# A change to a kernel

A Trainium2 kernel in Tile for eight cores. Each change is traced through the code before it is run; then its result is given, and at the end why.

## The inputs

From the reference program:

~~~python
D_MODEL = 2048
BATCH = 1
SEQ = 1024
DEPTH = 1
MEM_LEN = 256
EPS = 1e-6
Q_BLOCK = 128
NEG_BIG = 1e9
MLA_HEADS = 8
MLA_NOPE = 128
MLA_ROPE = 64
MLA_V = 128
MLA_Q_RANK = 512
MLA_KV_RANK = 512
ROPE_THETA = 10000.0
NSA_HEADS = 4
NSA_DK = 192
NSA_DV = 128
CMP_LEN = 32
CMP_STRIDE = 16
SLC_LEN = 64
SLC_TOPN = 16
WIN = 512
MEM_HEADS = 4
MEM_DH = 128
MLA_WIDTH = MLA_HEADS * MLA_V
NSA_WIDTH = NSA_HEADS * NSA_DV
MEM_WIDTH = MEM_HEADS * MEM_DH
MIX_WIDTH = MLA_WIDTH + NSA_WIDTH + MEM_WIDTH
IN_SPLITS = (
    MLA_Q_RANK, MLA_KV_RANK, MLA_ROPE, MLA_WIDTH,
    NSA_HEADS * NSA_DK, NSA_DK, NSA_DV, NSA_DK, NSA_DV,
    NSA_DK, NSA_DV, 3 * NSA_HEADS, NSA_WIDTH,
    MEM_WIDTH, MEM_WIDTH,
)
D_IN = sum(IN_SPLITS)
kernel_name = "hybrid_mla_nsa_memory_block"
_drawn_inputs = setup_float32
def setup_float32(seed: int = 0) -> dict:
    key = jax.random.key(0)
    ks = jax.random.split(key, 20)
    def nrm(k, shape, scale):
        return jax.random.normal(k, shape, jnp.float32) * scale
    def gain(k, shape):
        return 1.0 + 0.01 * jax.random.normal(k, shape, jnp.float32)
    return {
        "x": nrm(ks[0], (BATCH, SEQ, D_MODEL), 1.0),
        "mem": nrm(ks[1], (BATCH, MEM_LEN, D_MODEL), 1.0),
        "norm_g": gain(ks[2], (DEPTH, D_MODEL)),
        "w_in": nrm(ks[3], (DEPTH, D_MODEL, D_IN), D_MODEL ** -0.5),
        "q_norm_g": gain(ks[4], (DEPTH, MLA_Q_RANK)),
        "w_uq": nrm(ks[5], (DEPTH, MLA_Q_RANK, MLA_HEADS * (MLA_NOPE + MLA_ROPE)), MLA_Q_RANK ** -0.5),
        "kv_norm_g": gain(ks[6], (DEPTH, MLA_KV_RANK)),
        "w_ukv": nrm(ks[7], (DEPTH, MLA_KV_RANK, MLA_HEADS * (MLA_NOPE + MLA_V)), MLA_KV_RANK ** -0.5),
        "cmp_pe_k": nrm(ks[8], (DEPTH, CMP_LEN, NSA_DK), 0.02),
        "cmp_pe_v": nrm(ks[9], (DEPTH, CMP_LEN, NSA_DV), 0.02),
        "cmp_w1k": nrm(ks[10], (DEPTH, CMP_LEN * NSA_DK, NSA_DK), (CMP_LEN * NSA_DK) ** -0.5),
        "cmp_w2k": nrm(ks[11], (DEPTH, NSA_DK, NSA_DK), NSA_DK ** -0.5),
        "cmp_w1v": nrm(ks[12], (DEPTH, CMP_LEN * NSA_DV, NSA_DV), (CMP_LEN * NSA_DV) ** -0.5),
        "cmp_w2v": nrm(ks[13], (DEPTH, NSA_DV, NSA_DV), NSA_DV ** -0.5),
        "mem_norm_g": gain(ks[14], (DEPTH, D_MODEL)),
        "w_mem_kv": nrm(ks[15], (DEPTH, D_MODEL, 2 * MEM_WIDTH), D_MODEL ** -0.5),
        "w_out": nrm(ks[16], (DEPTH, MIX_WIDTH, D_MODEL), MIX_WIDTH ** -0.5),
        "final_norm_g": gain(ks[17], (D_MODEL,)),
    }
def setup_float32(seed=0):
    import zlib
    import numpy as np
    out = dict(_drawn_inputs(seed))
    spreads = {}
    factors = {'norm_g': 8.0,
     'q_norm_g': 8.0,
     'kv_norm_g': 8.0,
     'cmp_pe_k': 8.0,
     'cmp_pe_v': 64.0,
     'cmp_w1k': 4.211,
     'cmp_w2k': 4.26,
     'mem_norm_g': 8.0,
     'final_norm_g': 31.896}
    for name, (base, spread) in spreads.items():
        noise = np.random.default_rng([zlib.crc32(name.encode()), seed]).standard_normal(out[name].shape)
        drawn = base * np.exp(spread * noise) if base else spread * noise
        out[name] = __import__('jax').numpy.asarray(drawn.astype(out[name].dtype))
    for name, factor in factors.items():
        out[name] = (out[name] * factor).astype(out[name].dtype)
    return out
def setup_inputs():
    return {k: jnp.asarray(v).astype(jnp.bfloat16) for k, v in setup_float32(0).items()}
~~~

## The kernel

This version passes the check below. Parts that the changes do not touch are left out, as marked.

~~~python
import numpy as np
import ml_dtypes
from contextlib import ExitStack
import concourse.bass as bass
import concourse.tile as tile
from concourse import mybir
from concourse.kernels.custom_comms.mesh import (
    tile_mesh_allgather_device,
    tile_mesh_alltoall_device,
)
F32 = mybir.dt.float32
F16 = mybir.dt.float16
BF16 = mybir.dt.bfloat16
ACT = mybir.ActivationFunctionType
ALU = mybir.AluOpType
AX = mybir.AxisListType
NEG = -1e30
GROUPS = [list(range(8))]
ALL = ("core_a", "core_b", "hbm")
OFF_LORA, OFF_KR, OFF_ZMLA, OFF_QN, OFF_KV = 0, 1024, 1088, 2112, 2880
OFF_G, OFF_ZN, OFF_QM, OFF_ZM = 3840, 3852, 4364, 4876
def input_shard_spec():
    return {
        "x": (None, ALL, None),
        "mem": (None, ALL, None),
        "w_mem_kv": (None, None, ALL),
        "cmp_w1k": (None, ALL, None),
        "cmp_w1v": (None, ALL, None),
        "cmp_pe_k": (None, ALL, None),
        "cmp_pe_v": (None, ALL, None),
        "w_uq": (None, None, ALL),
        "w_ukv": (None, None, ALL),
    }
def _tables():
    i = np.arange(128)[:, None]
    msk = np.zeros((2, 128, 1024), np.float32)
    vld = np.zeros((2, 128, 4), np.float32)
    for par in range(2):
# ... lines 39 to 49 left out
    sl = 2.0 ** (-8.0 * np.arange(1, 5) / 4)
# ... lines 51 to 61 left out
        msk=msk.astype(bf), vld=vld, dmask=dmask.astype(bf), ali=ali.astype(np.float16),
        cs=cs.astype(np.float16), id16=np.eye(128, dtype=np.float16), idbf=np.eye(128).astype(bf),
    )
def kernel(tc, ins, outs):
    ET = mybir.EngineType
    with tc.manual_schedule(engines={ET.PE, ET.SP}):
        _body(tc, ins, outs)
def _body(tc, ins, outs):
    nc = tc.nc
    out = outs[0]
    PE, DVE, SC, PL, SP = nc.tensor, nc.vector, nc.scalar, nc.gpsimd, nc.sync
    T = {k: nc.inline_tensor(v, name=f"tab_{k}") for k, v in _tables().items()}
    pid = nc.partition_id()
    par = pid % 2
    hd = pid // 2
    wv = ins["w_in"][0].rearrange("(p k) c -> p k c", k=16)
    NS = 192.0 ** -0.5
    es = ExitStack()
    with es:
        cst = es.enter_context(tc.tile_pool(name="cst", bufs=1))
        wk = es.enter_context(tc.tile_pool(name="wk", bufs=2))
        psA = es.enter_context(tc.tile_pool(name="psA", bufs=2, space=bass.MemoryType.PSUM))
        psT = es.enter_context(tc.tile_pool(name="psT", bufs=2, space=bass.MemoryType.PSUM))
        psC = es.enter_context(tc.tile_pool(name="psC", bufs=2, space=bass.MemoryType.PSUM))
        def A():
            return psA.tile([128, 1024], F32, name="A", tag="A")
        def TF():
            return psT.tile([128, 512], F32, name="T", tag="T")
        def TT():
            return TF()[:].bitcast(F16)
        def C():
            return psC.tile([128, 512], F32, name="C", tag="C")
        xs = cst.tile([128, 2048], BF16, name="xs")
        for h in range(2):
            SP.dma_start(xs[:, h * 1024 : h * 1024 + 1024], ins["x"][0, :, h * 1024 : h * 1024 + 1024])
        id16 = cst.tile([128, 128], F16, name="id16")
        SC.dma_start(id16[:], T["id16"][:])
        gx = cst.tile([128, 16], BF16, name="gx")
        SC.dma_start(gx[:], ins["norm_g"][0].rearrange("(p k) -> p k", k=16))
        gm = cst.tile([128, 16], BF16, name="gm")
        SC.dma_start(gm[:], ins["mem_norm_g"][0].rearrange("(p k) -> p k", k=16))
        mhalf = cst.tile([128, 16], F32, name="mhalf")
        PL.memset(mhalf[:], -0.5)
        st1c = tc.tile_pool(name="st1", bufs=1, side="right")
        s1 = st1c.__enter__()
        atc = tc.tile_pool(name="at", bufs=1)
        at = atc.__enter__()
        e0c = tc.tile_pool(name="e0", bufs=1)
        e0 = e0c.__enter__()
        xT = s1.tile([128, 4, 8, 16, 32], F16, name="xT")
        memT = e0.tile([128, 8, 16, 32], F16, name="memT")
        xts = e0.tile([128, 4, 16, 32], F16, name="xts")
        mts = e0.tile([128, 16, 32], F16, name="mts")
        mt0 = e0.tile([128, 16, 32], F16, name="mt0")
        ms = e0.tile([32, 2048], BF16, name="ms")
        wA = e0.tile([128, 16, 128], BF16, name="wA")
        wB = e0.tile([128, 16, 128], BF16, name="wB")
        wC = s1.tile([128, 16, 128], BF16, name="wC")
        wD = s1.tile([128, 16, 256], BF16, name="wD")
        wE = s1.tile([128, 16, 128], BF16, name="wE")
        wF = s1.tile([128, 16, 128], BF16, name="wF")
        wG = s1.tile([128, 16, 128], BF16, name="wG")
        wmk = e0.tile([128, 16, 128], BF16, name="wmk")
# ... lines 125 to 132 left out
        SP.dma_start(wB[:, :, 64:128], wv[:, :, bass.ds(ob, 64)])
        SP.dma_start(wA[:], wv[:, :, bass.ds(pid * 128 + OFF_LORA, 128)])
        def load(dst, src, on):
            d = SP.dma_start(dst, src)
            tc.add_manual_dep(
                d.ins, on.ins.name,
                mybir.DependencyInfo(mybir.DependencyClass.Sync, mybir.DependencyReason.DATA),
                reason="keeps this load behind the exchange queued before it",
            )
        def rstd_diag(src, p, nm):
            j1 = e0.tile([128, 1024], BF16, name="j1", tag="j1", bufs=1)
            j2 = e0.tile([128, 1024], BF16, name="j2", tag="j2", bufs=1)
            sa = cst.tile([128, 1], F32, name=f"sa{nm}")
            sb = cst.tile([128, 1], F32, name=f"sb{nm}")
            DVE.scalar_tensor_tensor(j2[0:p, :], src[:, 0:1024], 1.0, src[:, 0:1024], ALU.mult, ALU.mult, accum_out=sb[0:p, :])
            SC.activation(j1[0:p, :], src[:, 1024:2048], ACT.Square, accum_out=sa[0:p, :])
            DVE.tensor_scalar(sa[0:p, :], sa[0:p, :], sb[0:p, :], 2048e-6, ALU.add, ALU.add)
            r = cst.tile([128, 1], F32, name=f"r{nm}")
            PL.tensor_tensor(r[0:p, :], sa[0:p, :], mhalf[0:p, 0:1], ALU.pow)
            dg = cst.tile([128, 128], F16, name=f"dg{nm}")
            DVE.tensor_scalar(dg[0:p, 0:p], id16[0:p, 0:p], r[0:p, :], 2048.0 ** 0.5, ALU.mult, ALU.mult)
            return dg
        gxf = cst.tile([128, 16], F32, name="gxf")
        gmf = cst.tile([128, 16], F32, name="gmf")
# ... lines 157 to 164 left out
        def ev_dve(q, k0, k1):
            DVE.tensor_tensor(
                xts[:, :, 4 * q + k0 : 4 * q + k1, :],
                px[q][:, k0 * 128 : k1 * 128].rearrange("p (k c i) -> p c k i", c=4, i=32),
                gxf[:, 4 * q + k0 : 4 * q + k1].unsqueeze(1).unsqueeze(3).to_broadcast([128, 4, k1 - k0, 32]),
                ALU.mult,
            )
        def ev_act(q, k):
            SC.activation(xts[:, :, 4 * q + k, :], px[q][:, k * 128 : k * 128 + 128].rearrange("p (c i) -> p c i", c=4), ACT.Copy, scale=gxf[:, 4 * q + k : 4 * q + k + 1])
# ... lines 174 to 180 left out
        with tc.collective(replica_groups=GROUPS, shared_outs=[xT[:]], sems=4, stream="x") as cc:
# ... lines 182 to 201 left out
        w1kA = at.tile([128, 4, 192], BF16, name="w1kA")
        w1kB = at.tile([128, 2, 192], BF16, name="w1kB")
        w1v = at.tile([128, 4, 128], BF16, name="w1v")
        w1k = ins["cmp_w1k"][0].rearrange("(l d) c -> d l c", d=192)
        peA = at.tile([128, 4], BF16, name="peA")
        peB = at.tile([128, 2], BF16, name="peB")
        peV = at.tile([128, 4], BF16, name="peV")
        pk = ins["cmp_pe_k"][0].rearrange("l d -> d l")
        w2k0 = at.tile([128, 192], BF16, name="w2k0")
        w2k1 = at.tile([128, 192], BF16, name="w2k1")
        w2v = at.tile([128, 128], BF16, name="w2v")
        PL.memset(w2k1[0:64, :], 0.0)
        msk = at.tile([128, 1024], BF16, name="msk")
        vld = at.tile([128, 4], F32, name="vld")
        dmask = at.tile([128, 128], BF16, name="dmask")
        idbf = at.tile([128, 128], BF16, name="idbf")
        cs = at.tile([128, 1024], F16, name="cs")
        ali = T["ali"]
        ksB = at.tile([65, 1024], F16, name="ksB")
        kwB = at.tile([65, 1024], F16, name="kwB")
        kcmB = at.tile([65, 128], F16, name="kcmB")
        wuq_r = at.tile([128, 4, 192], BF16, name="wuq_r")
        wukv_r = at.tile([128, 4, 256], BF16, name="wukv_r")
        gqk = at.tile([128, 8], BF16, name="gqk")
        q1n = at.tile([128, 512], F16, name="q1n")
        q2n = at.tile([65, 512], F16, name="q2n")
        g4 = at.tile([128, 512], F16, name="g4")
        qm = at.tile([128, 512], F16, name="qm")
        def early_loads(on):
            load(w1kA[:], w1k[0:128], on)
            load(w1kB[0:64], w1k[128:192, 0:2, :], on)
            load(w1kB[64:128], w1k[128:192, 2:4, :], on)
            load(w1v[:], ins["cmp_w1v"][0].rearrange("(l d) c -> d l c", d=128), on)
            load(peA[:], pk[0:128], on)
            load(peB[0:64], pk[128:192, 0:2], on)
            load(peB[64:128], pk[128:192, 2:4], on)
            load(peV[:], ins["cmp_pe_v"][0].rearrange("l d -> d l"), on)
        def late_loads(on):
            load(msk[:], T["msk"][:].rearrange("a p c -> p a c")[:, bass.ds(par, 1), :].rearrange("p a c -> p (a c)"), on)
            load(idbf[:], T["idbf"][:], on)
            load(vld[:], T["vld"][:].rearrange("a p c -> p a c")[:, bass.ds(par, 1), :].rearrange("p a c -> p (a c)"), on)
            load(ksB[64:65, :], ali[bass.ds(hd, 1), 0:1024], on)
            load(kwB[64:65, :], ali[bass.ds(hd, 1), 0:1024], on)
            load(kcmB[64:65, :], ali[bass.ds(hd, 1), 1024:1152], on)
            load(wuq_r[:], ins["w_uq"][0].rearrange("(k p) c -> p k c", p=128), on)
            load(wukv_r[:], ins["w_ukv"][0].rearrange("(k p) c -> p k c", p=128), on)
            load(gqk[:, 0:4], ins["q_norm_g"][0].rearrange("(k p) -> p k", p=128), on)
            load(gqk[:, 4:8], ins["kv_norm_g"][0].rearrange("(k p) -> p k", p=128), on)
            load(w2k0[:], ins["cmp_w2k"][0, 0:128, :], on)
            load(w2k1[64:128, :], ins["cmp_w2k"][0, 128:192, :], on)
            load(w2v[:], ins["cmp_w2v"][0], on)
            load(cs[:], T["cs"][:], on)
            load(wG[:], wv[:, :, bass.ds(hd * 128 + OFF_ZM, 128)], on)
            load(wE[:], wv[:, :, bass.ds(hd * 128 + OFF_ZN, 128)], on)
            load(wC[:], wv[:, :, bass.ds(pid * 128 + OFF_ZMLA, 128)], on)
            load(dmask[:], T["dmask"][:], on)
        lora = cst.tile([128, 1024], F16, name="lora")
        ssq_s = cst.tile([128, 8], F32, name="ssq_s")
        kvs = cst.tile([128, 1024], F16, name="kvs")
        sq = e0.tile([128, 1024], BF16, name="sq", tag="sq", bufs=1)
        ones = cst.tile([128, 1], BF16, name="ones")
        PL.memset(ones[:], 1.0)
        def nat(t, c):
            return t[:, 0:1024].rearrange("p (r c i) -> p r c i", c=2, i=64)[:, :, c, :]
        def proj(w, c):
            ps = C()
            first = None
            if isinstance(c, int):
                for q in range(2):
                    for k in range(16):
                        i = PE.matmul(ps[:, q * 256 : q * 256 + 256], w[:, k, :], xT[:, 2 * c + q, :, k, :], start=(k == 0), stop=(k == 15))
                        first = first or i
            else:
                for k in range(16):
                    i = PE.matmul(ps[:], w[:, k, :], xT[:, bass.ds(par * 2, 2), :, k, :].rearrange("p q r i -> p r q i"), start=(k == 0), stop=(k == 15))
                    first = first or i
            return ps, first
        def nat(t, c):
            return t[:, 0:1024].rearrange("p (r c q i) -> p c r q i", c=2, q=2, i=32)[:, c]
        def psv(c):
            return c[:].rearrange("p (q r i) -> p r q i", q=2, i=32)
        c, t0 = proj(wB, 0)
        early_loads(t0)
        DVE.tensor_copy(nat(kvs, 0), psv(c))
        c, t1 = proj(wB, 1)
        PL.memset(wD[:, :, 192:256], 0.0)
# ... lines 288 to 291 left out
        kv_all = cst.tile([128, 8, 1024], F16, name="kv_all")
        tile_mesh_allgather_device(tc, kv_all[:], kvs[:], "R p f -> S p R f", replica_groups=GROUPS, stream="kv")
        c, t2 = proj(wA, 0)
        DVE.tensor_copy(nat(lora, 0), psv(c))
        SC.activation(nat(sq, 0), psv(c), ACT.Square)
        DVE.tensor_tensor(mts[:], mt0[:], gmf[:].unsqueeze(2).to_broadcast([128, 16, 32]), ALU.mult)
        tile_mesh_allgather_device(tc, memT[:].rearrange("p r k i -> p r (k i)"), mts[:].rearrange("p k i -> p (k i)"), "R p f -> S p R f", replica_groups=GROUPS, stream="m")
        c, t3 = proj(wA, 1)
        load(wF[:], wv[:, :, bass.ds(hd * 128 + OFF_QM, 128)], t3)
        load(wmk[:], ins["w_mem_kv"][0].rearrange("(p k) c -> p k c", k=16), t3)
        DVE.tensor_copy(nat(lora, 1), psv(c))
        SC.activation(nat(sq, 1), psv(c), ACT.Square)
        kvf = kv_all[:].rearrange("p r f -> p (r f)")
        kcB = at.tile([128, 1040], F16, name="kcB")
# ... lines 306 to 310 left out
        def add_pe(src, pe, n, nm):
            t = at.tile([128, n, 64], F16, name=f"cp{nm}")
            DVE.tensor_tensor(
                t[:, :, 0:63],
                src.rearrange("p (n l) -> p l n", l=16)[:, 0:n, :],
                pe.unsqueeze(2).to_broadcast([128, n, 63]),
                ALU.add,
            )
            return t
        cpA = add_pe(kvf[:, bass.ds(pid * 4, 1008)], peA[:], 4, "A")
        cpB = add_pe(kcB[:, bass.ds(pid * 4, 1008)], peB[:], 2, "B")
        cpV = add_pe(kvf[:, bass.ds(pid * 4 + 1024, 1008)], peV[:], 4, "V")
        c, t4 = proj(wD[:, :, 0:128], par)
        DVE.tensor_scalar(q1n[:], c[:], NS, None, ALU.mult)
# ... lines 325 to 328 left out
        lora_all = cst.tile([128, 8, 1024], F16, name="lora_all")
        ssq_all = cst.tile([128, 8, 8], F32, name="ssq_all")
        with tc.collective(replica_groups=GROUPS, shared_outs=[lora_all[:], ssq_all[:]], sems=2, stream="lo") as cc:
# ... lines 332 to 335 left out
        c, t5 = proj(wD[:, :, 128:256], par)
# ... lines 337 to 339 left out
        late_loads(t5)
        c = C()
        for m in range(3):
            if m < 2:
                mm = [(w1kA[:, l, 64 * m : 64 * m + 128], cpA[:, l, 0:63]) for l in range(4)]
                mm += [(w1kB[:, l, 64 * m : 64 * m + 128], cpB[:, l, 0:63]) for l in range(2)]
            else:
                mm = [(w1v[:, l, :], cpV[:, l, 0:63]) for l in range(4)]
            for i, (lh, rh) in enumerate(mm):
                PE.matmul(c[:, 64 * m : 64 * m + 63], lh, rh, start=(i == 0), stop=(i == len(mm) - 1))
        hp = at.tile([128, 192], F16, name="hp")
        PL.memset(hp[:], 0.0)
        DVE.tensor_copy(
            hp[:].rearrange("p (m n) -> p m n", n=64)[:, :, 0:63],
            c[:, 0:192].rearrange("p (m n) -> p m n", n=64)[:, :, 0:63],
        )
        hp_all = at.tile([128, 8, 192], F16, name="hp_all")
        tile_mesh_allgather_device(tc, hp_all[:], hp[:], "R p f -> S p R f", replica_groups=GROUPS, stream="cm")
# ... lines 358 to 362 left out
        kmv = cst.tile([128, 256], F16, name="kmv")
        SC.copy(kmv[:], c[:, 0:256])
        e0c.__exit__(None, None, None)
        at2c = tc.tile_pool(name="at2", bufs=1)
        at2 = at2c.__enter__()
        kmv_all = at2.tile([128, 8, 256], F16, name="kmv_all")
# ... lines 369 to 372 left out
        gate = at.tile([128, 4, 3], F32, name="gate")
# ... lines 374 to 377 left out
        def v_nat(src, nm):
            t = TT()
            for b in range(8):
                PE.transpose(t[:, b * 128 : (b + 1) * 128], src[:, b * 128 : (b + 1) * 128], id16[:])
            v = at2.tile([128, 8, 128], F16, name=nm)
            DVE.tensor_copy(v[:].rearrange("p a b -> p (a b)"), t[:])
            return v
        vs = v_nat(kv_all[:, 3, :], "vs")
        vw = v_nat(kv_all[:, 5, :], "vw")
        km = at.tile([128, 256], F16, name="km")
        DVE.tensor_copy(km[:], kmv_all[:, bass.ds(hd, 1), :].rearrange("p a f -> p (a f)"))
        vmT = at.tile([128, 256], F16, name="vmT")
        DVE.tensor_copy(vmT[:], kmv_all[:, bass.ds(hd + 4, 1), :].rearrange("p a f -> p (a f)"))
        t = TT()
        for b in range(2):
            PE.transpose(t[:, b * 128 : (b + 1) * 128], vmT[:, b * 128 : (b + 1) * 128], id16[:])
        vm = at.tile([128, 2, 128], F16, name="vm")
        SC.copy(vm[:].rearrange("p a b -> p (a b)"), t[:, 0:256])
        kcmA = at.tile([128, 128], F16, name="kcmA")
        vcm = at.tile([128, 128], F16, name="vcm")
        def finish_compression():
            hs = at.tile([128, 3, 64], F32, name="hs")
            DVE.reduce_sum(hs[:].rearrange("p m n -> p (m n)"), hp_all[:].rearrange("p r f -> p f r"), axis=AX.X)
            th = at.tile([128, 3, 64], F32, name="hth")
            SC.activation(th[:], hs[:], ACT.Tanh, scale=0.5)
            h = at.tile([128, 3, 128], F16, name="hk")
            PL.memset(h[:], 0.0)
            DVE.scalar_tensor_tensor(h[:, :, 0:63], th[:, :, 0:63], 1.0, hs[:, :, 0:63], ALU.add, ALU.mult)
            c = C()
            PE.matmul(c[:, 0:128], w2k0[:, 0:128], h[:, 0, :], start=True, stop=False)
            PE.matmul(c[:, 0:128], w2k1[:, 0:128], h[:, 1, :], start=False, stop=True)
            PE.matmul(c[:, 128:256], w2k0[:, 64:192], h[:, 0, :], start=True, stop=False)
            PE.matmul(c[:, 128:256], w2k1[:, 64:192], h[:, 1, :], start=False, stop=True)
            PE.matmul(c[:, 256:384], h[:, 2, :], w2v[:], start=True, stop=True)
            DVE.tensor_scalar(kcmA[:], c[:, 0:128], 0.5, None, ALU.mult)
            DVE.tensor_scalar(kcmB[0:64, :], c[64:128, 128:256], 0.5, None, ALU.mult)
            DVE.tensor_scalar(vcm[:], c[:, 256:384], 0.5, None, ALU.mult)
        z_mla = cst.tile([128, 1024], F16, name="z_mla")
        u_n = at2.tile([128, 512], F16, name="u_n")
        u_m = at2.tile([128, 512], F16, name="u_m")
        def f_z(w, dst, sel):
            def go():
                ps, _ = proj(w, sel)
                th = wk.tile([128, 512], F32, name="th", tag="th")
                SC.activation(th[:], ps[:], ACT.Tanh, scale=0.5)
                if isinstance(sel, int):
                    for q in range(2):
                        DVE.scalar_tensor_tensor(
                            dst[:].rearrange("p (r c i) -> p c r i", c=4, i=32)[:, 2 * sel + q],
                            th[:, q * 256 : q * 256 + 256].rearrange("p (r i) -> p r i", i=32), 1.0,
                            ps[:, q * 256 : q * 256 + 256].rearrange("p (r i) -> p r i", i=32),
                            ALU.add, ALU.mult,
                        )
                else:
                    DVE.scalar_tensor_tensor(dst[:], th[:], 1.0, ps[:], ALU.add, ALU.mult)
            return go
        q1 = at2.tile([128, 1024], F16, name="q1")
        q2 = at2.tile([65, 1024], F16, name="q2")
        k1 = at2.tile([128, 1024], F16, name="k1")
        k2 = at2.tile([65, 1024], F16, name="k2")
        v = at2.tile([128, 8, 128], F16, name="v")
        PL.memset(q2[64:65, :], 0.0)
        PL.memset(k2[64:65, :], 0.0)
        fr = at.tile([128, 16], F32, name="fr")
        Fb = [at2.tile([128, 1024], F16, name=f"Fb{i}") for i in range(2)]
        csq = at2.tile([128, 1024], F16, name="csq")
        def rope(dst, t):
            t2 = wk.tile([64, 512], F32, name="t2", tag="t2")
            SC.copy(t2[:], t[64:128, :])
            DVE.tensor_tensor(dst, t[0:64, :], t2[:], ALU.add)
        def f_kr():
            krt = at2.tile([128, 1024], F16, name="krt")
            SC.copy(krt[0:64, :], kv_all[64:128, 7, :])
            DVE.tensor_copy(krt[64:96, :], kv_all[96:128, 7, :])
            DVE.tensor_copy(krt[96:128, :], kv_all[64:96, 7, :])
            for hf in range(2):
                sl = slice(hf * 512, hf * 512 + 512)
                t = wk.tile([128, 512], F32, name="th", tag="th")
                DVE.tensor_tensor(t[:], krt[:, sl], cs[:, sl], ALU.mult)
                rope(k2[0:64, sl], t)
        fr16 = at.tile([128, 16], F16, name="fr16")
        gqkf = at.tile([128, 8], F32, name="gqkf")
        wuq = at.tile([128, 4, 256], F16, name="wuq")
        wukv = at.tile([128, 4, 256], F16, name="wukv")
        def f_wmla():
            DVE.tensor_copy(gqkf[:], gqk[:])
            for k in range(4):
                g = gqkf[:, k : k + 1]
                DVE.tensor_scalar(wuq[:, k, 0:192], wuq_r[:, k, :], g, None, ALU.mult)
                DVE.tensor_scalar(wuq[:, k, 192:224], wuq_r[:, k, 160:192], g, None, ALU.mult)
                DVE.tensor_scalar(wuq[:, k, 224:256], wuq_r[:, k, 128:160], g, None, ALU.mult)
                DVE.tensor_scalar(wukv[:, k, :], wukv_r[:, k, :], gqkf[:, 4 + k : 5 + k], None, ALU.mult)
        def f_stats():
            fs = at.tile([128, 16], F32, name="fs")
            st = ssq_all[:]
            for i in range(2):
                DVE.reduce_sum(fs[:, 8 * i : 8 * i + 8], st[:, 4 * i : 4 * i + 4, :].rearrange("p r b -> p b r"), axis=AX.X)
            DVE.tensor_scalar(fs[:], fs[:], 1.0 / 512, 1e-6, ALU.mult, ALU.add)
            PL.tensor_tensor(fr[:], fs[:], mhalf[:], ALU.pow)
            DVE.tensor_copy(fr16[:], fr[:])
        def f_F(i):
            def go():
                for hf in range(2):
                    c = C()
                    for b in range(4):
                        bb = 8 * i + 4 * hf + b
                        PE.matmul(c[:, b * 128 : (b + 1) * 128], fr16[:, bb : bb + 1].to_broadcast([128, 128]), id16[:], start=True, stop=True)
                    SC.copy(Fb[i][:, hf * 512 : hf * 512 + 512], c[:])
                if i == 0:
                    DVE.scalar_tensor_tensor(csq[:], cs[:], NS, Fb[0][:], ALU.mult, ALU.mult)
            return go
        def lin(w, k0, c0, sl):
            c = C()
            for k in range(4):
                PE.matmul(c[:], w[:, k, c0 : c0 + 128], lora_all[:, k0 + k, sl], start=(k == 0), stop=(k == 3))
            return c
        def f_q1(hf):
            def go():
                sl = slice(hf * 512, hf * 512 + 512)
                c = lin(wuq, 0, 0, sl)
                DVE.scalar_tensor_tensor(q1[:, sl], c[:], NS, Fb[0][:, sl], ALU.mult, ALU.mult)
            return go
        def f_q2(hf):
            def go():
                sl = slice(hf * 512, hf * 512 + 512)
                c = lin(wuq, 0, 128, sl)
                t = wk.tile([128, 512], F32, name="th", tag="th")
                DVE.tensor_tensor(t[:], c[:], csq[:, sl], ALU.mult)
                rope(q2[0:64, sl], t)
            return go
        def f_k1(hf):
            def go():
                sl = slice(hf * 512, hf * 512 + 512)
                c = lin(wukv, 4, 0, sl)
                DVE.tensor_tensor(k1[:, sl], c[:], Fb[1][:, sl], ALU.mult)
            return go
        def f_v(hf):
            def go():
                c = C()
                for b in range(4):
                    for k in range(4):
                        PE.matmul(c[:, b * 128 : (b + 1) * 128], lora_all[:, 4 + k, hf * 512 + b * 128 : hf * 512 + (b + 1) * 128], wukv[:, k, 128:256], start=(k == 0), stop=(k == 3))
                for b in range(4):
                    SC.activation(v[:, hf * 4 + b, :], c[:, b * 128 : (b + 1) * 128], ACT.Copy, scale=fr[:, 8 + hf * 4 + b : 9 + hf * 4 + b])
            return go
        o1 = at2.tile([128, 2, 8, 64], F16, name="o1")
        o2 = at2.tile([128, 8, 128], F16, name="o2")
        bal = {"d": 0.0, "a": 0.0}
        class Part:
            def __init__(s, pairs, n, masks, gate, vals, tgt):
                s.pairs, s.n, s.masks, s.gate, s.vals, s.tgt = pairs, n, masks, gate, vals, tgt
        class Target:
            def __init__(s, nparts, write):
                s.left, s.write, s.ps = nparts, write, None
                s.first = True
        class Unit:
            def __init__(s, parts):
                s.parts = parts
            def S(s):
                a = A()
                s.P = wk.tile([128, 1024], F16, name="P", tag="P", bufs=3)
                off = 0
                for p in s.parts:
                    p.off = off
                    off += p.n
                    c0 = p.off
                    while c0 < p.off + p.n:
                        c1 = min(p.off + p.n, (c0 // 512 + 1) * 512)
                        r0, r1 = c0 - p.off, c1 - p.off
                        ms = [(max(m, r0), min(m + mk.shape[1], r1), m, mk) for m, mk in p.masks if m < r1 and m + mk.shape[1] > r0]
                        for i, (lh, rh) in enumerate(p.pairs):
                            PE.matmul(a[:, c0:c1], lh, rh[:, r0:r1], start=(i == 0), stop=(i == len(p.pairs) - 1 and not ms))
                        for i, (b0, b1, m, mk) in enumerate(ms):
                            PE.matmul(a[:, p.off + b0 : p.off + b1], idbf[:], mk[:, b0 - m : b1 - m], start=False, stop=(i == len(ms) - 1))
                        c0 = c1
                for p in s.parts:
                    sl = slice(p.off, p.off + p.n)
                    m = wk.tile([128, 1], F32, name="m", tag="m", bufs=8)
                    p.sm = wk.tile([128, 1], F32, name="sm", tag="sm", bufs=12)
                    DVE.reduce_max(m[:], a[:, sl], axis=AX.X, negate=True)
                    SC.activation(s.P[:, sl], a[:, sl], ACT.Exp, bias=m[:], accum_out=p.sm[:])
                    bal["d"] += 0.1 + p.n / 960
                    bal["a"] += 0.2 + p.n / 1200
            def D(s):
                for p in s.parts:
                    r = wk.tile([128, 1], F32, name="rc", tag="rc", bufs=8)
                    DVE.tensor_scalar(p.sm[:], p.sm[:], 1e-20, None, ALU.add)
                    DVE.reciprocal(r[:], p.sm[:])
                    p.dg = wk.tile([128, 128], F16, name="dg", tag="dg", bufs=8)
                    if p.gate is None:
                        DVE.tensor_scalar(p.dg[:], id16[:], r[:], None, ALU.mult)
                    else:
                        DVE.tensor_scalar(p.dg[:], id16[:], r[:], p.gate, ALU.mult, ALU.mult)
                    bal["d"] += 0.3
            def X(s):
                s.pt = wk.tile([128, 1024], F16, name="pt", tag="pt", bufs=3)
# ... lines 574 to 586 left out
            def V(s):
                for p in s.parts:
# ... lines 589 to 592 left out
                    for b in range(nb):
                        last = tg.left == 1 and b == nb - 1
                        PE.matmul(tg.ps[:, 0:128], p.vals[b], s.pt[:, p.off + b * 128 : p.off + (b + 1) * 128], start=tg.first, stop=last)
                        tg.first = False
                    tg.left -= 1
                    if tg.left == 0:
                        tg.write(tg.ps)
                        bal["d"] += 0.2
        def w_o1(t, j, u):
            def go(ps):
                DVE.scalar_tensor_tensor(
                    o1[:, t, 2 * j : 2 * j + 2, :],
                    ps[:, 0:128].rearrange("p (a b) -> p a b", a=2), 0.5,
                    u[:, j * 128 : (j + 1) * 128].rearrange("p (a b) -> p a b", a=2),
                    ALU.mult, ALU.mult,
                )
            return go
        def w_o2(b):
            def go(ps):
                DVE.scalar_tensor_tensor(o2[:, b, :], ps[:, 0:128], 0.5, z_mla[:, b * 128 : (b + 1) * 128], ALU.mult, ALU.mult)
            return go
        units = []
        for j in range(4):
# ... lines 616 to 620 left out
            tn, tm = Target(3, w_o1(0, j, u_n)), Target(1, w_o1(1, j, u_m))
# ... lines 622 to 624 left out
            cmp_ = Part([(qa, kcmA[:]), (qb, kcmB[:])], 128, [(0, msk[:, 512 + 128 * j : 640 + 128 * j])], gate[:, j, 0:1], [vcm[:]], tn)
            mem_ = Part([(qm[:, j * 128 : (j + 1) * 128], km[:])], 256, [], None, [vm[:, 0, :], vm[:, 1, :]], tm)
            if j == 0:
                groups = [[slc, win, mem_], [cmp_]]
            elif j < 3:
                groups = [[slc, mem_], [win, cmp_]]
            else:
                groups = [[mem_], [slc], [win, cmp_]]
            units += [Unit(g) for g in groups]
# ... lines 634 to 637 left out
        fill = {i: [] for i in range(len(units) + 3)}
        fill[0] = [f_kr, f_wmla, f_stats, f_F(0), finish_compression]
        fill[1] = [f_q1(0), f_q2(0)]
        fill[2] = [f_z(wG, u_m, par)]
        fill[3] = [f_z(wE, u_n, par)]
        fill[4] = [f_F(1), f_k1(0), f_q1(1)]
        fill[5] = [f_z(wC, z_mla, 0)]
        fill[6] = [f_z(wC, z_mla, 1)]
        fill[7] = [f_v(0), f_k1(1), f_q2(1)]
        fill[8] = [f_v(1)]
        w_out = None
        r1 = cst.tile([128, 2, 8, 64], F16, name="r1")
        r2 = cst.tile([128, 8, 128], F16, name="r2")
        N = len(units)
        for i in range(N + 3):
# ... lines 653 to 658 left out
            if i == 6:
                st1c.__exit__(None, None, None)
                wop = es.enter_context(tc.tile_pool(name="wop", bufs=1, side="right"))
                w_out = wop.tile([128, 16, 2048], BF16, name="w_out")
# ... lines 663 to 675 left out
        fin = es.enter_context(tc.tile_pool(name="fin", bufs=1, reuse_waits="tile"))
        gf = fin.tile([128, 2048], BF16, name="gf")
        SP.dma_start(gf[:], ins["final_norm_g"][:].partition_broadcast(128))
        ps = [A(), A()]
        r1v = r1[:].rearrange("p t (h a) i -> p t h (a i)", a=2)
        y = fin.tile([128, 2048], F32, name="y")
        yg = fin.tile([128, 2048], F32, name="yg")
        yo = fin.tile([128, 2048], BF16, name="yo")
        ssy = fin.tile([128, 4], F32, name="ssy")
        def omm(kc, lh, n, start, stop):
            PE.matmul(ps[n // 2][:, (n % 2) * 512 : (n % 2) * 512 + 512], lh, w_out[:, kc, n * 512 : (n + 1) * 512], start=start, stop=stop)
        for i, (kc, lh) in enumerate([(8 + h, r1v[:, 0, h]) for h in range(4)] + [(12 + h, r1v[:, 1, h]) for h in range(4)]):
            for n in range(4):
                omm(kc, lh, n, i == 0, False)
        for n in range(4):
# ... lines 691 to 694 left out
            jk = wk.tile([128, 512], BF16, name="jk", tag="jk")
            SC.activation(jk[:], y[:, sl], ACT.Square, accum_out=ssy[:, n : n + 1])
            (PL if n < 3 else DVE).tensor_tensor(yg[:, sl], y[:, sl], gf[:, sl], ALU.mult)
        st = fin.tile([128, 1], F32, name="st")
        DVE.reduce_sum(st[:], ssy[:], axis=AX.X)
        DVE.tensor_scalar(st[:], st[:], 1.0 / 2048, 1e-6, ALU.mult, ALU.add)
        ry = fin.tile([128, 1], F32, name="ry")
# ... lines 702 to 704 left out
        every = fin.tile([128, 8, 2048], BF16, name="every")
        tile_mesh_allgather_device(tc, every[:], yo[:], "R p f -> S p R f", replica_groups=GROUPS, stream="f")
        for R in range(8):
            SP.dma_start(out[0, R * 128 : R * 128 + 128, :], every[:, R, :])
~~~

## The check

Each version is built for the chip and then run in the instruction-level simulator with its race detector on. The run must end, and the outputs must be finite and agree with the reference within bounds. A version can fail by a data race, a semaphore race, a deadlock, NaN or inf, wrong values, a read of memory that it has not written, or a refusal by the build. The simulator fills memory that was never written with NaN and refuses most reads of bytes that still belong to an earlier tile. Tile gives a tile its slot at its first write; tiles of one tag take their slots in the order in which the code first writes them, while other ready work may be reordered; a deadlock over slots is found when the kernel is built.

## Change 1, to the kernel above

~~~diff
--- before.py
+++ after.py
@@ -87,6 +87,10 @@
             return psA.tile([128, 1024], F32, name="A", tag="A")
         def TF():
             return psT.tile([128, 512], F32, name="T", tag="T")
+        def CT():
+            flip[0] ^= 1
+            return TF() if flip[0] else C()
+        flip = [0]
         def TT():
             return TF()[:].bitcast(F16)
         def C():
@@ -132,13 +136,14 @@
         SP.dma_start(wB[:, :, 0:64], wv[:, :, bass.ds(oa, 64)])
         SP.dma_start(wB[:, :, 64:128], wv[:, :, bass.ds(ob, 64)])
         SP.dma_start(wA[:], wv[:, :, bass.ds(pid * 128 + OFF_LORA, 128)])
+        def after(i, on):
+            tc.add_manual_dep(
+                i.ins, on.ins.name,
+                mybir.DependencyInfo(mybir.DependencyClass.Sync, mybir.DependencyReason.DATA),
+                reason="keeps the transfer this starts behind the exchange queued before it",
+            )
         def load(dst, src, on):
-            d = SP.dma_start(dst, src)
-            tc.add_manual_dep(
-                d.ins, on.ins.name,
-                mybir.DependencyInfo(mybir.DependencyClass.Sync, mybir.DependencyReason.DATA),
-                reason="keeps this load behind the exchange queued before it",
-            )
+            after(SP.dma_start(dst, src), on)
         def rstd_diag(src, p, nm):
             j1 = e0.tile([128, 1024], BF16, name="j1", tag="j1", bufs=1)
             j2 = e0.tile([128, 1024], BF16, name="j2", tag="j2", bufs=1)
@@ -227,7 +232,12 @@
         q2n = at.tile([65, 512], F16, name="q2n")
         g4 = at.tile([128, 512], F16, name="g4")
         qm = at.tile([128, 512], F16, name="qm")
-        def early_loads(on):
+        def loads_a(on):
+            load(wuq_r[:], ins["w_uq"][0].rearrange("(k p) c -> p k c", p=128), on)
+            load(wukv_r[:], ins["w_ukv"][0].rearrange("(k p) c -> p k c", p=128), on)
+            load(gqk[:, 0:4], ins["q_norm_g"][0].rearrange("(k p) -> p k", p=128), on)
+            load(gqk[:, 4:8], ins["kv_norm_g"][0].rearrange("(k p) -> p k", p=128), on)
+        def loads_b(on):
             load(w1kA[:], w1k[0:128], on)
             load(w1kB[0:64], w1k[128:192, 0:2, :], on)
             load(w1kB[64:128], w1k[128:192, 2:4, :], on)
@@ -236,17 +246,13 @@
             load(peB[0:64], pk[128:192, 0:2], on)
             load(peB[64:128], pk[128:192, 2:4], on)
             load(peV[:], ins["cmp_pe_v"][0].rearrange("l d -> d l"), on)
-        def late_loads(on):
             load(msk[:], T["msk"][:].rearrange("a p c -> p a c")[:, bass.ds(par, 1), :].rearrange("p a c -> p (a c)"), on)
             load(idbf[:], T["idbf"][:], on)
             load(vld[:], T["vld"][:].rearrange("a p c -> p a c")[:, bass.ds(par, 1), :].rearrange("p a c -> p (a c)"), on)
             load(ksB[64:65, :], ali[bass.ds(hd, 1), 0:1024], on)
             load(kwB[64:65, :], ali[bass.ds(hd, 1), 0:1024], on)
             load(kcmB[64:65, :], ali[bass.ds(hd, 1), 1024:1152], on)
-            load(wuq_r[:], ins["w_uq"][0].rearrange("(k p) c -> p k c", p=128), on)
-            load(wukv_r[:], ins["w_ukv"][0].rearrange("(k p) c -> p k c", p=128), on)
-            load(gqk[:, 0:4], ins["q_norm_g"][0].rearrange("(k p) -> p k", p=128), on)
-            load(gqk[:, 4:8], ins["kv_norm_g"][0].rearrange("(k p) -> p k", p=128), on)
+        def loads_c(on):
             load(w2k0[:], ins["cmp_w2k"][0, 0:128, :], on)
             load(w2k1[64:128, :], ins["cmp_w2k"][0, 128:192, :], on)
             load(w2v[:], ins["cmp_w2v"][0], on)
@@ -263,8 +269,9 @@
         PL.memset(ones[:], 1.0)
         def nat(t, c):
             return t[:, 0:1024].rearrange("p (r c i) -> p r c i", c=2, i=64)[:, :, c, :]
+        early = [True]
         def proj(w, c):
-            ps = C()
+            ps = (CT if early[0] else C)()
             first = None
             if isinstance(c, int):
                 for q in range(2):
@@ -281,7 +288,6 @@
         def psv(c):
             return c[:].rearrange("p (q r i) -> p r q i", q=2, i=32)
         c, t0 = proj(wB, 0)
-        early_loads(t0)
         DVE.tensor_copy(nat(kvs, 0), psv(c))
         c, t1 = proj(wB, 1)
         PL.memset(wD[:, :, 192:256], 0.0)
@@ -292,13 +298,15 @@
         kv_all = cst.tile([128, 8, 1024], F16, name="kv_all")
         tile_mesh_allgather_device(tc, kv_all[:], kvs[:], "R p f -> S p R f", replica_groups=GROUPS, stream="kv")
         c, t2 = proj(wA, 0)
-        DVE.tensor_copy(nat(lora, 0), psv(c))
+        ev = DVE.tensor_copy(nat(lora, 0), psv(c))
         SC.activation(nat(sq, 0), psv(c), ACT.Square)
-        DVE.tensor_tensor(mts[:], mt0[:], gmf[:].unsqueeze(2).to_broadcast([128, 16, 32]), ALU.mult)
+        mi = DVE.tensor_tensor(mts[:], mt0[:], gmf[:].unsqueeze(2).to_broadcast([128, 16, 32]), ALU.mult)
+        after(mi, ev)
         tile_mesh_allgather_device(tc, memT[:].rearrange("p r k i -> p r (k i)"), mts[:].rearrange("p k i -> p (k i)"), "R p f -> S p R f", replica_groups=GROUPS, stream="m")
         c, t3 = proj(wA, 1)
         load(wF[:], wv[:, :, bass.ds(hd * 128 + OFF_QM, 128)], t3)
         load(wmk[:], ins["w_mem_kv"][0].rearrange("(p k) c -> p k c", k=16), t3)
+        loads_a(t3)
         DVE.tensor_copy(nat(lora, 1), psv(c))
         SC.activation(nat(sq, 1), psv(c), ACT.Square)
         kvf = kv_all[:].rearrange("p r f -> p (r f)")
@@ -317,10 +325,8 @@
                 ALU.add,
             )
             return t
-        cpA = add_pe(kvf[:, bass.ds(pid * 4, 1008)], peA[:], 4, "A")
-        cpB = add_pe(kcB[:, bass.ds(pid * 4, 1008)], peB[:], 2, "B")
-        cpV = add_pe(kvf[:, bass.ds(pid * 4 + 1024, 1008)], peV[:], 4, "V")
         c, t4 = proj(wD[:, :, 0:128], par)
+        loads_b(t4)
         DVE.tensor_scalar(q1n[:], c[:], NS, None, ALU.mult)
         c = C()
         for j in range(8):
@@ -337,24 +343,7 @@
         PL.memset(q2n[64:65, :], 1.0)
         DVE.tensor_scalar(q2n[0:64, :], c[0:64, :], NS, None, ALU.mult)
         SC.copy(g4[:], c[:])
-        late_loads(t5)
-        c = C()
-        for m in range(3):
-            if m < 2:
-                mm = [(w1kA[:, l, 64 * m : 64 * m + 128], cpA[:, l, 0:63]) for l in range(4)]
-                mm += [(w1kB[:, l, 64 * m : 64 * m + 128], cpB[:, l, 0:63]) for l in range(2)]
-            else:
-                mm = [(w1v[:, l, :], cpV[:, l, 0:63]) for l in range(4)]
-            for i, (lh, rh) in enumerate(mm):
-                PE.matmul(c[:, 64 * m : 64 * m + 63], lh, rh, start=(i == 0), stop=(i == len(mm) - 1))
-        hp = at.tile([128, 192], F16, name="hp")
-        PL.memset(hp[:], 0.0)
-        DVE.tensor_copy(
-            hp[:].rearrange("p (m n) -> p m n", n=64)[:, :, 0:63],
-            c[:, 0:192].rearrange("p (m n) -> p m n", n=64)[:, :, 0:63],
-        )
-        hp_all = at.tile([128, 8, 192], F16, name="hp_all")
-        tile_mesh_allgather_device(tc, hp_all[:], hp[:], "R p f -> S p R f", replica_groups=GROUPS, stream="cm")
+        loads_c(t5)
         c, _ = proj(wF, par)
         DVE.tensor_scalar(qm[:], c[:], 128.0 ** -0.5, None, ALU.mult)
         c = C()
@@ -385,14 +374,36 @@
         vs = v_nat(kv_all[:, 3, :], "vs")
         vw = v_nat(kv_all[:, 5, :], "vw")
         km = at.tile([128, 256], F16, name="km")
-        DVE.tensor_copy(km[:], kmv_all[:, bass.ds(hd, 1), :].rearrange("p a f -> p (a f)"))
         vmT = at.tile([128, 256], F16, name="vmT")
-        DVE.tensor_copy(vmT[:], kmv_all[:, bass.ds(hd + 4, 1), :].rearrange("p a f -> p (a f)"))
-        t = TT()
-        for b in range(2):
-            PE.transpose(t[:, b * 128 : (b + 1) * 128], vmT[:, b * 128 : (b + 1) * 128], id16[:])
         vm = at.tile([128, 2, 128], F16, name="vm")
-        SC.copy(vm[:].rearrange("p a b -> p (a b)"), t[:, 0:256])
+        def mem_kv():
+            DVE.tensor_copy(km[:], kmv_all[:, bass.ds(hd, 1), :].rearrange("p a f -> p (a f)"))
+            DVE.tensor_copy(vmT[:], kmv_all[:, bass.ds(hd + 4, 1), :].rearrange("p a f -> p (a f)"))
+            t = TT()
+            for b in range(2):
+                PE.transpose(t[:, b * 128 : (b + 1) * 128], vmT[:, b * 128 : (b + 1) * 128], id16[:])
+            SC.copy(vm[:].rearrange("p a b -> p (a b)"), t[:, 0:256])
+        hp = at.tile([128, 192], F16, name="hp")
+        hp_all = at.tile([128, 8, 192], F16, name="hp_all")
+        PL.memset(hp[:], 0.0)
+        def partial_compression():
+            cpA = add_pe(kvf[:, bass.ds(pid * 4, 1008)], peA[:], 4, "A")
+            cpB = add_pe(kcB[:, bass.ds(pid * 4, 1008)], peB[:], 2, "B")
+            cpV = add_pe(kvf[:, bass.ds(pid * 4 + 1024, 1008)], peV[:], 4, "V")
+            c = C()
+            for m in range(3):
+                if m < 2:
+                    mm = [(w1kA[:, l, 64 * m : 64 * m + 128], cpA[:, l, 0:63]) for l in range(4)]
+                    mm += [(w1kB[:, l, 64 * m : 64 * m + 128], cpB[:, l, 0:63]) for l in range(2)]
+                else:
+                    mm = [(w1v[:, l, :], cpV[:, l, 0:63]) for l in range(4)]
+                for i, (lh, rh) in enumerate(mm):
+                    PE.matmul(c[:, 64 * m : 64 * m + 63], lh, rh, start=(i == 0), stop=(i == len(mm) - 1))
+            DVE.tensor_copy(
+                hp[:].rearrange("p (m n) -> p m n", n=64)[:, :, 0:63],
+                c[:, 0:192].rearrange("p (m n) -> p m n", n=64)[:, :, 0:63],
+            )
+            tile_mesh_allgather_device(tc, hp_all[:], hp[:], "R p f -> S p R f", replica_groups=GROUPS, stream="cm")
         kcmA = at.tile([128, 128], F16, name="kcmA")
         vcm = at.tile([128, 128], F16, name="vcm")
         def finish_compression():
@@ -478,7 +489,7 @@
         def f_F(i):
             def go():
                 for hf in range(2):
-                    c = C()
+                    c = CT()
                     for b in range(4):
                         bb = 8 * i + 4 * hf + b
                         PE.matmul(c[:, b * 128 : (b + 1) * 128], fr16[:, bb : bb + 1].to_broadcast([128, 128]), id16[:], start=True, stop=True)
@@ -487,7 +498,7 @@
                     DVE.scalar_tensor_tensor(csq[:], cs[:], NS, Fb[0][:], ALU.mult, ALU.mult)
             return go
         def lin(w, k0, c0, sl):
-            c = C()
+            c = CT()
             for k in range(4):
                 PE.matmul(c[:], w[:, k, c0 : c0 + 128], lora_all[:, k0 + k, sl], start=(k == 0), stop=(k == 3))
             return c
@@ -513,7 +524,7 @@
             return go
         def f_v(hf):
             def go():
-                c = C()
+                c = CT()
                 for b in range(4):
                     for k in range(4):
                         PE.matmul(c[:, b * 128 : (b + 1) * 128], lora_all[:, 4 + k, hf * 512 + b * 128 : hf * 512 + (b + 1) * 128], wukv[:, k, 128:256], start=(k == 0), stop=(k == 3))
@@ -524,12 +535,13 @@
         o2 = at2.tile([128, 8, 128], F16, name="o2")
         bal = {"d": 0.0, "a": 0.0}
         class Part:
-            def __init__(s, pairs, n, masks, gate, vals, tgt):
-                s.pairs, s.n, s.masks, s.gate, s.vals, s.tgt = pairs, n, masks, gate, vals, tgt
+            def __init__(s, pairs, n, masks, gate, vals, tgt, col=0):
+                s.pairs, s.n, s.masks, s.gate, s.vals, s.tgt, s.col = pairs, n, masks, gate, vals, tgt, col
         class Target:
-            def __init__(s, nparts, write):
-                s.left, s.write, s.ps = nparts, write, None
-                s.first = True
+            def __init__(s, nparts, write, cols=1):
+                s.left = [nparts] * cols
+                s.seen = [False] * cols
+                s.write, s.ps = write, None
         class Unit:
             def __init__(s, parts):
                 s.parts = parts
@@ -591,60 +603,66 @@
                         tg.ps = C()
                     nb = p.n // 128
                     for b in range(nb):
-                        last = tg.left == 1 and b == nb - 1
-                        PE.matmul(tg.ps[:, 0:128], p.vals[b], s.pt[:, p.off + b * 128 : p.off + (b + 1) * 128], start=tg.first, stop=last)
-                        tg.first = False
-                    tg.left -= 1
-                    if tg.left == 0:
+                        last = tg.left[p.col] == 1 and b == nb - 1
+                        PE.matmul(
+                            tg.ps[:, p.col * 128 : p.col * 128 + 128], p.vals[b], s.pt[:, p.off + b * 128 : p.off + (b + 1) * 128],
+                            start=not tg.seen[p.col], stop=last,
+                        )
+                        tg.seen[p.col] = True
+                    tg.left[p.col] -= 1
+                    if not any(tg.left):
                         tg.write(tg.ps)
                         bal["d"] += 0.2
-        def w_o1(t, j, u):
+        o1a = at2.tile([128, 512], F16, name="o1a")
+        def w_sw(j):
             def go(ps):
-                DVE.scalar_tensor_tensor(
-                    o1[:, t, 2 * j : 2 * j + 2, :],
-                    ps[:, 0:128].rearrange("p (a b) -> p a b", a=2), 0.5,
-                    u[:, j * 128 : (j + 1) * 128].rearrange("p (a b) -> p a b", a=2),
-                    ALU.mult, ALU.mult,
-                )
+                sl = slice(j * 128, (j + 1) * 128)
+                DVE.scalar_tensor_tensor(o1a[:, sl], ps[:, 0:128], 0.5, u_n[:, sl], ALU.mult, ALU.mult)
             return go
+        def w_cmp(ps):
+            t = wk.tile([128, 512], F16, name="oc", tag="oc", bufs=1)
+            DVE.scalar_tensor_tensor(t[:], ps[:], 0.5, u_n[:], ALU.mult, ALU.mult)
+            DVE.tensor_tensor(o1[:, 0].rearrange("p s i -> p (s i)"), t[:], o1a[:], ALU.add)
+        def w_mem(ps):
+            DVE.scalar_tensor_tensor(o1[:, 1].rearrange("p s i -> p (s i)"), ps[:], 0.5, u_m[:], ALU.mult, ALU.mult)
         def w_o2(b):
             def go(ps):
                 DVE.scalar_tensor_tensor(o2[:, b, :], ps[:, 0:128], 0.5, z_mla[:, b * 128 : (b + 1) * 128], ALU.mult, ALU.mult)
             return go
         units = []
+        t_cmp, t_mem = Target(1, w_cmp, 4), Target(1, w_mem, 4)
+        cmps, mems = [], []
         for j in range(4):
             qa = q1n[:, j * 128 : (j + 1) * 128]
             qb = q2n[:, j * 128 : (j + 1) * 128]
             nk = (2 * j + 2) * 128
             lo = max(0, 2 * j - 4) * 128
             nw = nk - lo
-            tn, tm = Target(3, w_o1(0, j, u_n)), Target(1, w_o1(1, j, u_m))
+            tn = Target(2, w_sw(j))
             mks = [(nw - 256, msk[:, 0:256])] + ([(0, msk[:, 256:512])] if j >= 2 else [])
             slc = Part([(qa, ksA), (qb, ksB[:])], nk, [(nk - 256, msk[:, 0:256])], gate[:, j, 1:2], [vs[:, b, :] for b in range(8)], tn)
             win = Part([(qa, kwA[:, lo:nk]), (qb, kwB[:, lo:nk])], nw, mks, gate[:, j, 2:3], [vw[:, lo // 128 + b, :] for b in range(nw // 128)], tn)
-            cmp_ = Part([(qa, kcmA[:]), (qb, kcmB[:])], 128, [(0, msk[:, 512 + 128 * j : 640 + 128 * j])], gate[:, j, 0:1], [vcm[:]], tn)
-            mem_ = Part([(qm[:, j * 128 : (j + 1) * 128], km[:])], 256, [], None, [vm[:, 0, :], vm[:, 1, :]], tm)
-            if j == 0:
-                groups = [[slc, win, mem_], [cmp_]]
-            elif j < 3:
-                groups = [[slc, mem_], [win, cmp_]]
-            else:
-                groups = [[mem_], [slc], [win, cmp_]]
-            units += [Unit(g) for g in groups]
+            cmps.append(Part([(qa, kcmA[:]), (qb, kcmB[:])], 128, [(0, msk[:, 512 + 128 * j : 640 + 128 * j])], gate[:, j, 0:1], [vcm[:]], t_cmp, j))
+            mems.append(Part([(qm[:, j * 128 : (j + 1) * 128], km[:])], 256, [], None, [vm[:, 0, :], vm[:, 1, :]], t_mem, j))
+            units += [Unit([slc, win])] if j < 2 else [Unit([slc]), Unit([win])]
+        units += [Unit(mems), Unit(cmps)]
         n_nsa = len(units)
         for b in range(8):
             n = (b + 1) * 128
             units.append(Unit([Part([(q1[:, b * 128 : n], k1[:]), (q2[:, b * 128 : n], k2[:])], n, [(n - 128, dmask[:])], None, [v[:, i, :] for i in range(8)], Target(1, w_o2(b)))]))
         fill = {i: [] for i in range(len(units) + 3)}
-        fill[0] = [f_kr, f_wmla, f_stats, f_F(0), finish_compression]
-        fill[1] = [f_q1(0), f_q2(0)]
-        fill[2] = [f_z(wG, u_m, par)]
-        fill[3] = [f_z(wE, u_n, par)]
-        fill[4] = [f_F(1), f_k1(0), f_q1(1)]
-        fill[5] = [f_z(wC, z_mla, 0)]
-        fill[6] = [f_z(wC, z_mla, 1)]
-        fill[7] = [f_v(0), f_k1(1), f_q2(1)]
-        fill[8] = [f_v(1)]
+        f_kr()
+        f_wmla()
+        f_stats()
+        partial_compression()
+        for f in (f_F(0), f_F(1), f_q1(0), f_q2(0), f_k1(0), f_v(0), f_q1(1), f_q2(1), f_k1(1), f_v(1)):
+            f()
+        early[0] = False
+        fill[0] = [mem_kv]
+        fill[1] = [finish_compression, f_z(wG, u_m, par)]
+        fill[2] = [f_z(wE, u_n, par)]
+        fill[3] = [f_z(wC, z_mla, 0)]
+        fill[4] = [f_z(wC, z_mla, 1)]
         w_out = None
         r1 = cst.tile([128, 2, 8, 64], F16, name="r1")
         r2 = cst.tile([128, 8, 128], F16, name="r2")
@@ -656,7 +674,7 @@
                 units[i].S()
             for f in fill.get(i, []):
                 f()
-            if i == 6:
+            if i == 4:
                 st1c.__exit__(None, None, None)
                 wop = es.enter_context(tc.tile_pool(name="wop", bufs=1, side="right"))
                 w_out = wop.tile([128, 16, 2048], BF16, name="w_out")
~~~

### Trace

1. The hunks, in the diff's order.
 - `CT()` and `flip`: alternate between psT tag T and psC tag C.
 - `after`: the manual dependency, taken out of `load`.
 - `loads_a`, `loads_b`, `loads_c`: the same loads regrouped, now on t3, t4 and t5.
 - `early` and `proj`: `CT` until the flag falls.
 - `early_loads(t0)` removed; `after(mi, ev)` added; `loads_a(t3)` and `loads_b(t4)` added.
 - `cpA`, `cpB`, `cpV`, the `hp` matmuls and the "cm" gather move into `partial_compression`; the `km`/`vm` work moves into `mem_kv`.
 - `f_F`, `lin`, `f_v`: `CT`.
 - `Part.col`, and `Target` with `cols`: one PSUM tile holds up to four column groups.
 - `o1a` (at2), `oc` (wk, bufs=1), `w_sw`, `w_cmp`, `w_mem`.
 - Units regrouped: 8 NSA units where there were 9. `fill` is shortened; `st1c` closes at i == 4.

2. PSUM shape: does a T tile serve where C served? `TF()` and `C()` both give [128, 512] F32, one 2 KiB bank. A holds 2×2 banks, T 2, C 2, so 8 in all, unchanged. `CT` names `C` before its def, but its first call comes after it. Closed.

3. Could the alternation form a slot cycle? PE is in program order. `proj(wB, 0)` takes T, `proj(wB, 1)` C, `proj(wA, 0)` T, and so on. Each tile's readers are DVE or SC copies, traced directly behind it. The third T waits only for readers of the first, which need no later PE work. In the moved run, `f_F(0)` takes two tiles, each drained by `SC.copy(Fb[i]...)`; `f_q2(0)` drains through `csq`, written after both halves of `Fb[0]`. No reader waits for a later tile.

4. Do the regrouped loads arrive ahead of their users, with SP in program order? `wuq_r`, `wukv_r`, `gqk` wait for t3 and feed `f_wmla`. `w1kA`, `w1kB`, `w1v`, the `pe` tiles and `msk` wait for t4; their users are in `partial_compression` and the units. `cs`, `w2k0`, `wG`, `wE`, `wC` wait for t5; `f_kr` is traced long after. Between t3 and t5 the printed PE lines read none of the destinations still queued, so SP stalled on t4 or t5 holds back nothing that PE needs to reach it. Every former load is still present: 8 early and 18 late become 4+14+8.

5. `after(mi, ev)`: both are DVE instructions and `ev` is traced first. `ev` needs the `wA` projection; that projection does not need `mts` or `memT`. The added edge has no return path.

6. Moved compression: who writes `hp` before the gather? `PL.memset(hp[:], 0.0)` fills all 192 columns, and `tensor_copy` overwrites 0:63 of each 64. The cp tiles leave column 63 unwritten, but the matmuls read `cpA[:, l, 0:63]`. `kvf` and `kcB` are made earlier. `finish_compression` in fill[1] comes after the call; its `hp_all` comes from the gather. `add_pe` writes into `at` while `at2` is open, as `fs` and `hs` also do. These tiles keep their own space in `at`.

7. Moved MLA work, in order: `f_wmla` writes `wuq`; `f_stats` writes `fr16`; `f_F(0)` writes `Fb[0]` and `csq`; `f_F(1)` writes `Fb[1]`; then q, k, v. `f_k1` reads `Fb[1]`, `f_v` reads `fr`, and both are ready. Row 64 of `q2` and `k2` is zeroed at definition. `early[0] = False` follows, so `f_z` uses C.

8. Unit widths against the 1024-column A, P and pt. j=0: 256+256. j=1: 512+512. j=2: 768, then 768. j=3: 1024, then 768 with lo=256. mems: 4×256. cmps: 4×128. All fit. For j=1, `win` begins at 512, a bank edge. For j=2, `win` runs bank 0 with mask (0, 256) and bank 1 with mask at 512; each bank gets `start` once, and the mask carries the stop.

9. Does a shared bank lose partial sums? The Trainium skill's PSUM page says `first_mm` clears the bits of the whole bank in its quadrants but not the data, so an open second group would be damaged. In mems, column 0 runs b=0 (start) and b=1 (stop), then column 1 starts; column 0 is complete, and nothing accumulates into it again. In cmps each column has one matmul. In S the four cmp parts also run pair, then mask, then the next part. `tn` uses column 0 only: slc starts, win continues with `seen[0]` true. For j=2 and 3 it stays open over two units, but holds its own C bank. This suspicion fails on the sequence of issue.

10. Is a C slot exhausted by an open `tn`? One of two slots is held between V(2) and V(3), and between V(4) and V(5). The loop's `range(N + 3)` suggests a lag of three, though the exact lag line is left out. Fills end at 4, and an f_z needs only one C at a time. The second slot remains.

11. Writers: `w_mem` reads [128, 512], and `any(tg.left)` falls to false only after the fourth column. `w_cmp` reads all of `o1a`; `w_sw(0..3)` are traced before it, since cmps is the last NSA unit. Flat order: the former `2*j : 2*j+2` of 64 equals j*128, the same layout. Operands are DVE-legal: one PSUM input, others SBUF from partition 0. `u_n` comes at fill[2]; the unseen V position decides whether V(0) could precede it. The earlier kernel already needed `u_m` at fill[2] for V(0), so that place is early enough.

12. Small tags: `dg` has 8 slots; mems and cmps take 4+4. The next D reuses a slot released by X of mems, and that X needs no later `dg`. `sm` has 12, with 8 for these two units. `oc` is used once.

13. Closing `st1c` at i == 4: `wG` was read in fill[1], `wE` in fill[2], `wC` and `xT` in fill[3] and fill[4]. The exit stands after the fill loop of that iteration. No printed line reads s1 afterwards.

14. Space, since `o1a` and `oc` add 1024 bytes each, with small tiles rounded up to 32. cst 49152; wk 26496; at 36672; at2 33792; together 146112. `w_out` adds 65536, giving 211648. The Trainium skill's SBUF page gives about 208 KiB usable, 212992. The printed tiles fit with about 1,200 bytes left; tiles in the omitted lines are not counted, so a narrow doubt about the build remains.

15. Weighing: no race, cycle or unwritten read follows from the printed lines. The riskiest new access is the four column groups in one bank, closed by `start=not tg.seen[p.col]` together with parts issued one after another. The remaining doubt is the tight space and the unseen lines that use `n_nsa`. The forecast is that the check passes.

Verdict before the run: it passes the check (chance of passing: 77 in 100).

### Result

The version passed the check.

## Why change 1 passed

A near version read memory that it had not written, or went out of bounds:

~~~text
concourse.bass_interp.WorkerFailure: Worker process crashed during simulation: 3 (exit code 1)
Worker 3 raised RuntimeError: Attempt to read data for sbuf tensor peA_324 (id: 42) accessed memory that's uninitialized
~~~

From that version to this one:

~~~diff
--- before.py
+++ after.py
@@ -326,7 +326,4 @@
             )
             return t
-        cpA = add_pe(kvf[:, bass.ds(pid * 4, 1008)], peA[:], 4, "A")
-        cpB = add_pe(kcB[:, bass.ds(pid * 4, 1008)], peB[:], 2, "B")
-        cpV = add_pe(kvf[:, bass.ds(pid * 4 + 1024, 1008)], peV[:], 4, "V")
         c, t4 = proj(wD[:, :, 0:128], par)
         loads_b(t4)
@@ -391,4 +388,7 @@
         PL.memset(hp[:], 0.0)
         def partial_compression():
+            cpA = add_pe(kvf[:, bass.ds(pid * 4, 1008)], peA[:], 4, "A")
+            cpB = add_pe(kcB[:, bass.ds(pid * 4, 1008)], peB[:], 2, "B")
+            cpV = add_pe(kvf[:, bass.ds(pid * 4 + 1024, 1008)], peV[:], 4, "V")
             c = C()
             for m in range(3):
~~~

The place most likely to break is the moved load of `peA`. The old kernel issued it in `early_loads(t0)`, ahead of `cpA = add_pe(...)`. The change issues it in `loads_b(t4)`, after `proj(wD[:, :, 0:128], par)`. The three `add_pe` calls now stand in `partial_compression`, which is called only after `f_stats()`. So the loads of `peA`, `peB` and `peV` are traced first, and Tile can make the reads wait for them.

The near version keeps the calls above `c, t4 = proj(...)`, and so above `loads_b(t4)`. There the DVE add reads a tile whose only load comes later in the code. Tile builds read-after-write waits from the accesses already traced, so no wait on that load can exist. The message reports this: "Attempt to read data for sbuf tensor peA_324 (id: 42) accessed memory that's uninitialized". It names the tile but not the instruction. The only printed read of `peA` is the add that makes `cpA`. `peB` and `peV` have the same order there, but no message reports them.

The deciding rule comes from the code order, Tile's dependency tracking and the message. A chip run of the near version was not run.

The trace in hindsight. Step 4 decided it: "their users are in `partial_compression` and the units" places the readers of `w1kA`, `w1v` and the `pe` tiles after `loads_b(t4)`. The load count holds: 8+18 equals 4+14+8.

Step 14 recounts exactly: 49152+26496+36672+33792 is 146112, 211648 with `w_out`, leaving about 1,200 of about 212,800. The pass settles its doubt that the build might lack space.

Steps 10, 11 and 12 leaned on left-out lines for the lag, the place of V and the content of X. The pass settles these for the simulator. Step 9's bank reasoning holds: each column group ends before the next one starts.

To carry over. When a change moves loads to a later point, check for each destination that every reader is also traced after the new load, since Tile gives no wait to a read that the code places ahead of its only writer.
